# A change to a kernel

A Trainium2 kernel in raw Bass. Each change is traced through the code before it is run; then its result is given, and at the end why.

## The inputs

From the reference program:

~~~python
D_MODEL = 1024
BATCH = 1
SEQ = 256
DEPTH = 1
DEC_BATCH = 1
DEC_SEQ = 64
PAST_LEN = 512
CHUNK = 64
N_META = 16
N_HEADS = 8
N_KV = 2
Q_PER_KV = N_HEADS // N_KV
HEAD_DIM = 64
D_ATTN = N_HEADS * HEAD_DIM
D_KV = N_KV * HEAD_DIM
WINDOW = 128
WIN_CHUNKS = WINDOW // CHUNK
ROPE_DIM = HEAD_DIM // 4
ROPE_THETA = 500000.0
D_RNN = D_MODEL
N_RNN_BLOCKS = 8
RNN_BLOCK = D_RNN // N_RNN_BLOCKS
CONV_W = 4
LRU_C = 8.0
N_GROUPS = 4
EXPERTS_PER_GROUP = 4
N_EXPERTS = N_GROUPS * EXPERTS_PER_GROUP
TOP_K_INNER = 2
D_EXPERT = 512
ALPHA = (2 * DEPTH) ** 0.25
BETA = (8 * DEPTH) ** -0.25
LN_EPS = 1e-5
D_IN = D_ATTN + 2 * D_KV + 2 * D_RNN + 2 * D_MODEL
IN_SPLITS = (D_ATTN, D_ATTN + D_KV, D_ATTN + 2 * D_KV, D_ATTN + 2 * D_KV + D_RNN, D_ATTN + 2 * D_KV + 2 * D_RNN)
kernel_name = 'hybrid_swa_sink_rglru_hmoe_stream_step'
~~~

The reference program's inputs, by name, type and shape:

~~~text
x_prompt: float32 [1, 256, 1024]
x_sample: float32 [1, 64, 1024]
cache_meta_k: float32 [1, 1, 16, 2, 64]
cache_meta_v: float32 [1, 1, 16, 2, 64]
cache_win_k: float32 [1, 1, 128, 2, 64]
cache_win_v: float32 [1, 1, 128, 2, 64]
state_conv: float32 [1, 1, 3, 1024]
state_h: float32 [1, 1, 1024]
meta_tokens: float32 [16, 1024]
ln_in_g: float32 [1024]
ln_in_b: float32 [1024]
w_in: float32 [1, 1024, 4864]
b_gate: float32 [1, 2048]
attn_sinks: float32 [1, 8]
conv_w: float32 [1, 4, 1024]
conv_b: float32 [1, 1024]
w_rg_a: float32 [1, 8, 128, 128]
b_rg_a: float32 [1, 1024]
w_rg_x: float32 [1, 8, 128, 128]
b_rg_x: float32 [1, 1024]
lru_lambda: float32 [1, 1024]
w_branch_attn: float32 [1, 512, 1024]
w_branch_rnn: float32 [1, 1024, 1024]
w_out: float32 [1, 1024, 1024]
ln1_g: float32 [1, 1024]
ln1_b: float32 [1, 1024]
w_group: float32 [1, 1024, 4]
b_group: float32 [1, 4]
w_router: float32 [1, 1024, 4, 4]
b_router: float32 [1, 4, 4]
w_gate: float32 [1, 16, 1024, 512]
w_up: float32 [1, 16, 1024, 512]
w_down: float32 [1, 16, 512, 1024]
ln2_g: float32 [1, 1024]
ln2_b: float32 [1, 1024]
~~~

## The kernel

This version passes the check below. Parts that the changes do not touch are left out, as marked.

~~~python
from contextlib import ExitStack
import numpy as np
import concourse.bass as bass
from concourse import mybir
F32 = mybir.dt.float32
I32 = mybir.dt.int32
ALU = mybir.AluOpType
ACT = mybir.ActivationFunctionType
AX_X = mybir.AxisListType.X
P = 128
D = 1024
KD = D // P
SEQ, DEC, META = 256, 64, 16
NTOK = SEQ + DEC
NALL = NTOK + META
CHUNK, WIN = 64, 128
NH, NKV, HD = 8, 2, 64
# ... lines 18 to 21 left out
LRU_C = 8.0
# ... lines 23 to 28 left out
NE = NG * EPG
FE = 512
KF = FE // P
TILE_ROWS = (128, 128, DEC + META)
OUT_ROWS = (128, 128, DEC)
TP = META + SEQ
# ... lines 35 to 45 stand in the diff
NUNIT = 32
C_XR = QKV
C_GR = C_XR + D
C_GL = C_GR + D
def const_layout():
    cols, at = {}, 0
# ... lines 52 to 54 left out
        cols[name] = (at, at + n)
        at += n
    return cols, at
CC, NCONST = const_layout()
# ... lines 59 to 92 left out
NVEC = _at
class Ring:
    def __init__(self, banks, full, free, names):
        self.banks, self.full, self.free = banks, full, free
# ... lines 97 to 103 left out
    def claim(self, eng, name):
        _, free, n = self.sems(name)
        if n >= 1:
            eng.wait_ge(free, n)
        return self.bank(name)
    def arrived(self, eng, name):
        full, _, n = self.sems(name)
# ... lines 111 to 113 left out
        _, free, n = self.sems(name)
        eng.wait_ge(free, n + 1)
    def f_full(self, name):
        return self.sems(name)[0]
# ... lines 118 to 121 left out
        self.eng, self.sem, self.n = eng, sem, 0
# ... lines 123 to 128 left out
def wait_past(eng, sem, n):
    if not (isinstance(n, int) and n == 0):
        eng.wait_ge(sem, n)
# ... lines 132 to 136 left out
def chunk_blocks(c):
# ... lines 138 to 140 left out
    out, at, end = [], 0, off + hi - lo
    while at < end:
        out.append((at, min(P, end - at)))
        at += P
# ... lines 145 to 154 stand in the diff
        m += [("r", c), ("i", c)]
    gr = iter(range(KD))
# ... lines 157 to 161 left out
        for _ in range(GR_AFTER[c]):
            m.append(("gr", next(gr)))
    for mm in range(KD):
# ... lines 165 to 172 left out
def build(nc, t, outs):
    (y_prompt, y_sample, meta_k, meta_v, win_k, win_v, conv_p, h_p, new_k, new_v, conv_s, h_s) = outs
    with ExitStack() as ctx:
        def sb(name, shape, dt=F32):
            return ctx.enter_context(nc.sbuf_tensor(name, shape, dt))
        def sem(name):
            return ctx.enter_context(nc.semaphore(name))
        EXP = KD * FE + KD * FE + KF * D
        slots = sb("expert_slots", [P, 3 * EXP])
        NWORK = 3 * D + KD * (NALL + META) + 2 * KD * NTOK + 4 * NTOK + 160
        work = sb("work", [P, NWORK])
        const = sb("const", [P, NCONST])
# ... lines 185 to 191 stand in the diff
            def take(self, *dims):
                n = int(np.prod(dims))
                ap = self.t[:, self.at:self.at + n]
                self.at += n
                assert self.at <= self.end, (self.at, self.end)
                if len(dims) == 2:
                    ap = ap.rearrange("p (a b) -> p a b", b=dims[1])
                if len(dims) == 3:
                    ap = ap.rearrange("p (a b c) -> p a b c", b=dims[1], c=dims[2])
                return ap
        def cst(name):
            return const[:, CC[name][0]:CC[name][1]]
        ident, before, ones = cst("ident"), cst("before"), cst("ones")
# ... lines 205 to 222 left out
        w_gate = [slots[:, i * EXP:i * EXP + KD * FE].rearrange("p (k f) -> p k f", f=FE) for i in range(3)]
        w_up = [slots[:, i * EXP + KD * FE:i * EXP + 2 * KD * FE].rearrange("p (k f) -> p k f", f=FE)
                for i in range(3)]
        w_down = [slots[:, i * EXP + 2 * KD * FE:(i + 1) * EXP].rearrange("p (k f) -> p k f", f=D)
# ... lines 227 to 231 left out
        attnT = area.take(4, NTOK)
        merged = area.take(KD, NTOK)
        z1T = rnnT
# ... lines 235 to 243 stand in the diff
        yg = [[fin.take(D) for _ in range(2)] for _ in range(3)]
        sm = Area(small, 0, 900)
        vrow = sm.take(P)
# ... lines 247 to 255 left out
        sp4, nsp4 = sm.take(KD), sm.take(KD)
        sp_t = [sm.take(KD) for _ in range(6)]
# ... lines 258 to 274 left out
        count_e, ov, ov_end, base = (rt.take(NE) for _ in range(4))
        ov_cmp, ov_exp = rt.take(NOV, NE), rt.take(NOV)
        eps = cst("eps")
        def vc(name, i, n=1):
            return vcol[:, VEC[name][0] + i:VEC[name][0] + i + n]
        banks = [ctx.enter_context(nc.psum_tensor(f"bank{i}", [P, 512], F32)) for i in range(8)]
# ... lines 281 to 287 stand in the diff
        lam_ready, lam_exp, cols_ready = sem("lam_ready"), sem("lam_exp"), sem("cols_ready")
        x_in = [sem(f"x_in{j}") for j in range(3)]
        norm_in = sem("norm_in")
        vec_in = sem("vec_in")
# ... lines 292 to 309 left out
        gelu_sq, gelu_cube, gelu_tanh = [sem(f"gelu_{n}") for n in ("sq", "cube", "tanh")]
# ... lines 311 to 315 left out
        z1_out = sem("z1_out")
        lg_exp_in, lg_exp = sem("lg_exp_in"), sem("lg_exp")
# ... lines 318 to 341 stand in the diff
            elif u < U_RG:
                M.arrived(eng, ("xr", 2 * (u - U_XR) + 1))
# ... lines 344 to 351 left out
        def unit_loaded(eng, u):
# ... lines 353 to 355 left out
            eng.wait_ge(unit_in[u % RING], n)
        block = ctx.enter_context(nc.Block())
        @block.sync
        def _(sp):
            w_in = t["w_in"][0].rearrange("(k p) n -> p k n", p=P)
# ... lines 361 to 366 stand in the diff
            def unit(u):
                if u >= RING:
                    unit_consumed(sp, u - RING)
                dst, done = ring[u % RING], unit_in[u % RING]
                wide = dst.rearrange("p (k n) -> p k n", n=256)
                if u == U_RG:
                    half = dst.rearrange("p (w n e) -> p w n e", w=2, e=P)
                    sp.dma_start(half[:, 0], t["w_rg_a"][0].rearrange("n c e -> c n e")).then_inc(done, 16)
                    sp.dma_start(half[:, 1], t["w_rg_x"][0].rearrange("n c e -> c n e")).then_inc(done, 16)
                elif u < U_MERGE:
                    col = 256 * u if u < U_RG else C_GR + 256 * (u - U_GR)
                    sp.dma_start(wide, w_in[:, :, col:col + 256]).then_inc(done, 16)
                elif u < U_OUT:
                    mp, kind = divmod(u - U_MERGE, 4)
                    cols = slice(256 * mp, 256 * mp + 256)
                    if kind < 2:
                        col = C_GL + D * kind + 256 * mp
                        sp.dma_start(wide, w_in[:, :, col:col + 256]).then_inc(done, 16)
                    elif kind == 2:
                        for g in range(NKV):
                            src = w_pa[256 * g:256 * g + 256, cols].rearrange("(c d) n -> d c n", d=HD)
                            sp.dma_start(wide[HD * g:HD * g + HD, 0:4], src).then_inc(done, 16)
                    else:
                        sp.dma_start(wide, w_pr[:, cols].rearrange("(k p) n -> p k n", p=P)).then_inc(done, 16)
# ... lines 391 to 407 stand in the diff
            M.emptied(sp, ("PV", CHUNKS - 1))
            sp.wait_ge(tail_staged, 1)
            sp.wait_ge(kv_out, 16 * 6)
# ... lines 411 to 416 left out
            for u in range(NUNIT - RING, NUNIT):
                unit_consumed(sp, u)
# ... lines 419 to 435 stand in the diff
            sp.wait_ge(out_done, 48)
            sp.wait_ge(kv_out, 96)
# ... lines 438 to 444 stand in the diff
                pool.dma_start(vrow[a:b, :], src.rearrange(spec, p=P)).then_inc(vec_in, 16)
            for name, key in (("conv_b", "conv_b"), ("b_a", "b_rg_a"), ("b_x", "b_rg_x"), ("lam", "lru_lambda"),
                              ("b_gate", "b_gate")):
                a, b = VEC[name]
                pool.dma_start(vrow[a:b, :], t[key][0].rearrange("(c p) -> c p", p=P)).then_inc(vec_in, 16)
            a, b = VEC["state_h"]
            pool.dma_start(vrow[a:b, :], t["state_h"][0, 0].rearrange("(c p) -> c p", p=P)).then_inc(vec_in, 16)
            for h in range(2):
                src = t["attn_sinks"][0].rearrange("(c h) -> h c", h=2)[h:h + 1, :].to_broadcast([HD, 4])
                pool.dma_start(sink[HD * h:HD * h + HD, :], src, allow_slow_non_contiguous=True).then_inc(sink_in, 16)
            flat = "r h d -> r (h d)"
            pool.dma_start(kW, t["cache_win_k"][0, 0].rearrange(flat)).then_inc(cache_in, 16)
            pool.dma_start(vW, t["cache_win_v"][0, 0].rearrange(flat)).then_inc(cache_in, 16)
            pool.dma_start(kS[DEC:DEC + META, :], t["cache_meta_k"][0, 0].rearrange(flat)).then_inc(cache_in, 16)
# ... lines 459 to 471 stand in the diff
            for j in range(3):
                n = TILE_ROWS[j]
# ... lines 474 to 500 left out
            def gather(i, s):
                nc.gpsimd.indirect_dma_start(
                    out=xg[s][0:CAP, :], out_offset=None, in_=z1_dram[:, :],
                    in_offset=bass.IndirectOffsetOnAxis(ap=index_i[0:CAP, i:i + 1], axis=0)).then_inc(xg_in[s], 16)
            pool.wait_ge(route_done, 1)
            for i in range(NE):
                if i >= 3:
# ... lines 508 to 524 stand in the diff
                        out=yg[j][k][0:OUT_ROWS[j], :], out_offset=None, in_=y_dram[:, :],
                        in_offset=bass.IndirectOffsetOnAxis(ap=slot_i[0:OUT_ROWS[j], k, j:j + 1], axis=0))\
                        .then_inc(yg_in[j], 16)
# ... lines 528 to 536 stand in the diff
                    for k in range(4):
                        kk = 4 * h + k
                        mm = nc.tensor.transpose(b[:, k * P:k * P + n], rows[0:n, j, kk * P:kk * P + P], ident[0:n, 0:n])
                    mm.then_inc(S.f_full((kind, j, h)), 1)
# ... lines 541 to 544 left out
            for j in range(3):
# ... lines 546 to 548 left out
                for u in range(3):
# ... lines 550 to 552 left out
                    b = M.claim(pe, ("qkv", j, u))
                    for k in range(KD):
# ... lines 555 to 560 stand in the diff
                b = M.claim(pe, name)
                o = (c % 2) * P
                n = rhs(0).shape[-1]
                for k in range(kk):
                    mm = nc.tensor.matmul(b[:, 0:n], w[:, k, o:o + P], rhs(k), start=(k == 0), stop=(k == kk - 1))
                mm.then_inc(M.f_full(name), 1)
# ... lines 567 to 692 left out
            for i in range(3):
                mm = nc.tensor.matmul(b[:, NE * 3:NE * 4], ones, e_sum[:, i, :], start=(i == 0), stop=(i == 2))
            mm.then_inc(S.f_full("ranks"), 1)
            pe.wait_ge(selected, 1)
            b = S.claim(pe, "index")
            for k in range(2):
                for j in range(3):
                    mm = nc.tensor.matmul(b[0:CAP, 0:NITEM], rank_hot[:, k, CAP * j:CAP * j + CAP], item_hot[:, k, NITEM * j:NITEM * j + NITEM],
                                          start=(k == 0 and j == 0), stop=(k == 1 and j == 2))
            mm.then_inc(S.f_full("index"), 1)
# ... lines 703 to 752 stand in the diff
            step = Steps(act, act_step)
            run = nc.scalar.activation
            def norm_rows_load(g, b):
                for i, name in enumerate((g, b)):
                    row = t[name] if len(t[name].shape) == 2 else t[name].rearrange("(o d) -> o d", o=1)
                    act.dma_start(gb[:, i, :], row.to_broadcast([P, D])).then_inc(norm_in, 16)
            def deviation(i, j, n):
                act.wait_ge(var_ready, 3 * i + j + 1)
                run(rstd[0:n, j:j + 1], mv[0:n, j, 1:2], ACT.Sqrt, bias=eps[0:n, :], scale=1.0).then_inc(std_ready, 1)
            norm_rows_load("ln_in_g", "ln_in_b")
            act.wait_ge(const_in, 16)
            for j in range(3):
                deviation(0, j, TILE_ROWS[j])
            for j in range(3):
                n = TILE_ROWS[j]
                for h in range(2):
                    b = S.arrived(act, ("zT", j, h)).rearrange("p (k n) -> p k n", n=P)
                    if j == 2:
                        nc.scalar.copy(zT[:, 4 * h:4 * h + 4, 0:META], b[:, :, DEC:DEC + META])
                    at = META + P * j
                    nc.scalar.copy(zT[:, 4 * h:4 * h + 4, at:at + n], b[:, :, 0:n]).then_inc(S.f_free(("zT", j, h)), 1)
            act.wait_ge(lam_ready, 1)
            run(sp_t[1], sp_t[0], ACT.Exp, scale=-1.0).then_inc(lam_exp, 1)
            for j in range(3):
                n = TILE_ROWS[j]
                for u in range(3):
                    b = M.arrived(act, ("qkv", j, u))
                    if u < NKV:
                        dst = qkv[0:n, j, 0:NH * HD].rearrange("p (c g d) -> p g c d", g=NKV, d=HD)[:, u]
                        src = b[0:n, 0:256].rearrange("p (c d) -> p c d", d=HD)
                    else:
                        dst, src = qkv[0:n, j, NH * HD:QKV], b[0:n, 0:256]
                    nc.scalar.copy(dst, src).then_inc(M.f_free(("qkv", j, u)), 1)
            for c in range(KD):
                b = M.arrived(act, ("xr", c))
                nc.scalar.copy(xpad[:, c, GAP:GAP + TP], b[:, 0:TP])
                nc.scalar.copy(xpad[:, c, TP + 2 * GAP:XPAD], b[:, TP:NALL]).then_inc(M.f_free(("xr", c)), 1)
            for j in range(3):
                n = OUT_ROWS[j]
                b = M.arrived(act, ("QT", j)).rearrange("p (c x q) -> p x c q", c=4, q=CHUNK)
                for x in range(n // CHUNK):
                    cp = nc.scalar.copy(qT[:, 2 * j + x, :].rearrange("p (c q) -> p c q", q=CHUNK), b[:, x])
                cp.then_inc(M.f_free(("QT", j)), 1)
            b = M.arrived(act, "KT")
            nc.scalar.copy(kT, b[:, 0:NALL]).then_inc(M.f_free("KT"), 1)
            b = M.arrived(act, "KS")
            nc.scalar.copy(kTs, b[:, 0:WIN + DEC + META]).then_inc(M.f_free("KS"), 1)
# ... lines 800 to 863 left out
            turned(2)
# ... lines 865 to 893 stand in the diff
        def _(dve):
            step = Steps(dve, dve_step)
            V = nc.vector
            tt, stt, ts = V.tensor_tensor, V.scalar_tensor_tensor, V.tensor_scalar
            def alone(inst):
                step(inst)
                step.settle()
            def moments(j, n):
                for h in range(2):
                    step(V.bn_stats(stats[0:n, j, 6 * h:6 * h + 6], rows[0:n, j, 512 * h:512 * h + 512]))
                step.settle()
                V.bn_aggr(mv[0:n, j, :], stats[0:n, j, :]).then_inc(var_ready, 1)
            def normed(i, j, n):
                dve.wait_ge(std_ready, 3 * i + j + 1)
                alone(V.reciprocal(rstd[0:n, j:j + 1], rstd[0:n, j:j + 1]))
                dve.wait_ge(var_ready, 3 * i + j + 1)
                alone(ts(rows[0:n, j, :], rows[0:n, j, :], mv[0:n, j, 0:1], rstd[0:n, j:j + 1], ALU.subtract, ALU.mult))
                if j == 0:
# ... lines 912 to 922 stand in the diff
            alone(ts(sp_t[1], vc("lam", 0, KD), -1.0, None, ALU.mult))
            tt(sp_t[0], sp_t[1], vc("lam", 0, KD), ALU.max).then_inc(lam_ready, 1)
            step(ts(hba, vc("b_a", 0, KD), 0.5, None, ALU.mult))
            step(ts(hbx, vc("b_x", 0, KD), 0.5, None, ALU.mult))
            step(ts(hbg, vc("b_gate", 0, 2 * KD), 0.5, None, ALU.mult))
            step(V.memset(xpad[:, :, 0:GAP], 0.0))
            states = vc("state_conv", 0, GAP * KD).rearrange("p (j c) -> p c j", c=KD)
            step(V.tensor_copy(xpad[:, :, TP + GAP:TP + 2 * GAP], states))
            dve.wait_ge(lam_exp, 1)
            alone(ts(sp_t[2], sp_t[1], 2.0, None, ALU.add))
            alone(V.reciprocal(sp_t[2], sp_t[2]))
            alone(tt(sp_t[2], sp_t[2], sp_t[1], ALU.mult))
            alone(tt(sp_t[3], sp_t[2], sp_t[2], ALU.mult))
            alone(ts(sp_t[4], sp_t[3], 1.0 / 17, None, ALU.mult))
            for k in (15, 13, 11, 9, 7, 5, 3):
                alone(stt(sp_t[4], sp_t[4], 1.0 / k, sp_t[3], ALU.add, ALU.mult))
            alone(stt(sp_t[4], sp_t[4], 1.0, sp_t[2], ALU.add, ALU.mult))
            alone(ts(sp_t[5], vc("lam", 0, KD), -1.0, 0.0, ALU.mult, ALU.max))
            alone(stt(sp_t[5], sp_t[4], 2.0, sp_t[5], ALU.mult, ALU.add))
            alone(ts(sp4, sp_t[5], 0.5 * LRU_C, None, ALU.mult))
            ts(nsp4, sp_t[5], -0.5 * LRU_C, None, ALU.mult).then_inc(cols_ready, 1)
            rot = [gel[0][:, 80 * i:80 * i + 80].rearrange("p (h d) -> p h d", d=HALF) for i in range(4)]
            for j in range(3):
                n = TILE_ROWS[j]
                for u in range(3):
# ... lines 948 to 955 left out
                step(tt(x1, rot[0][0:n], rot[1][0:n], ALU.subtract))
                step.settle()
                tt(x2, rot[2][0:n], rot[3][0:n], ALU.add).then_inc(roped, 1)
                dve.wait_ge(roped, j + 1)
            for c in range(0, KD, 2):
                for q in (c, c + 1):
                    M.emptied(dve, ("xr", q))
                    step(ts(xc[:, q, :], xpad[:, q, 0:TW], vc("conv_w", q), vc("conv_b", q), ALU.mult, ALU.add))
# ... lines 964 to 1035 left out
                    .then_inc(rnn_made, 1)
            for k, at in ((0, TP), (1, XPAD - GAP)):
# ... lines 1038 to 1044 stand in the diff
                    b = M.arrived(dve, (proj, m))
                    stt(mtmp[m % 2][w], mtmp[m % 2][w], 1.0, b[:, 0:NTOK], ALU.add, ALU.mult)\
# ... lines 1047 to 1049 left out
                tt(merged[:, m, :], mtmp[m % 2][0], mtmp[m % 2][1], ALU.add).then_inc(merge_made, 1)
            b = S.arrived(dve, "tail")
            V.tensor_copy(stage_rows[0:64, :], b[0:64, 0:P]).then_inc(S.f_free("tail"), 1)
# ... lines 1053 to 1137 left out
            inst.then_inc(selected, 1)
            alone(tt(ov_cmp, bc(ov_end.unsqueeze(1), NOV, NE), bc(cst("iota_ov").unsqueeze(2), NOV, NE), ALU.is_le))
# ... lines 1140 to 1168 stand in the diff
                dve.wait_ge(yg_in[j], 32)
                for k in range(2):
# ... lines 1171 to 1194 left out
~~~

## The check

Each version is built for the chip and then run in the instruction-level simulator with its race detector on. The run must end, and the outputs must be finite and agree with the reference within bounds. A version can fail by a data race, a semaphore race, a deadlock, NaN or inf, wrong values, a read of memory that it has not written, or a refusal by the build. The simulator fills memory that was never written with NaN and refuses most reads of bytes that still belong to an earlier tile.

## Change 1, to the kernel above

~~~diff
--- before.py
+++ after.py
@@ -35,11 +35,13 @@
 GAP = CONVW - 1
 TW = TP + GAP + DEC
 XPAD = TW + GAP
-CAP = 80
+FIRST, REST = 64, 32
+CAP = FIRST + REST
 LEVELS = NTOK // CAP
-NOV = 2 * NTOK // (CAP + 1) if CAP else 0
-NOV = min(NOV, 8)
+NOV = 2 * NTOK // (CAP + 1)
 NITEM = NE + NOV
+W_COUNT, W_REST, W_BEFORE, W_TOTAL = NOV, NOV + 1, NOV + 1 + NE, NOV + 1 + 2 * NE
+NWORD = W_TOTAL + 1
 UNIT = KD * 256
 RING = 6
 U_QKV, U_XR, U_RG, U_GR, U_MERGE, U_OUT = 0, 3, 7, 8, 12, 28
@@ -145,10 +147,10 @@
     return out + [(end, META)]
 def pe_fills():
     m, s = [], []
-    s.append("vec")
     for j in range(3):
         s += [("zT", j, h) for h in range(2)]
         m += [("qkv", j, u) for u in range(3)]
+    s.append("vec")
     m += [("xr", c) for c in range(KD)]
     m += [("QT", j) for j in range(3)] + ["KT", "KS"]
     for c in range(KD):
@@ -185,7 +187,7 @@
         small = sb("small", [P, 900])
         index_i = sb("index_i", [P, NITEM], I32)
         slot_i = sb("slot_i", [P, 2, 3], I32)
-        ctrl_i = sb("ctrl_i", [P, NOV + 1], I32)
+        ctrl_i = sb("ctrl_i", [P, NWORD], I32)
         class Area:
             def __init__(self, tensor, base, end):
                 self.t, self.at, self.end = tensor, base, end
@@ -235,9 +237,9 @@
         ea = Area(work, 3 * D, NWORK)
         xg = [ea.take(D) for _ in range(3)]
         xT = [ea.take(KD, CAP) for _ in range(3)]
-        hT = [ea.take(KF, CAP) for _ in range(3)]
-        yo = [ea.take(D) for _ in range(3)]
-        htmp = [ea.take(CAP) for _ in range(KF)]
+        yo = [ea.take(512) for _ in range(3)]
+        th_a, hid_a, hT_a = ea.take(256), ea.take(256), ea.take(256)
+        th_b, hid_b, hT_b, yo_b = ea.take(P), ea.take(P), ea.take(P), ea.take(256)
         gb = sb("norm_rows", [P, 2, D])
         mtmp = [[gb[:, i, NTOK * w:NTOK * w + NTOK] for w in range(2)] for i in range(2)]
         fin = Area(slots, 0, 3 * EXP)
@@ -281,7 +283,7 @@
         names_m, names_s = pe_fills()
         M = Ring(banks[0:4], [sem(f"m_full{i}") for i in range(4)], [sem(f"m_free{i}") for i in range(4)], names_m)
         S = Ring(banks[4:8], [sem(f"s_full{i}") for i in range(4)], [sem(f"s_free{i}") for i in range(4)], names_s)
-        TB, HB, YB = banks[0:2], banks[2:4] + banks[6:8], banks[4:6]
+        TB, HB, TH, YB, BB = banks[0:2], banks[2:5], banks[5], banks[6], banks[7]
         z1_dram = nc.dram_tensor("z1_rows", [NTOK, D], F32, kind="Internal")
         y_dram = nc.dram_tensor("expert_rows", [NITEM * CAP, D], F32, kind="Internal")
         const_in = sem("const_in")
@@ -318,24 +320,31 @@
         chosen = sem("chosen")
         selected = sem("selected")
         route_done = sem("route_done")
-        zeroed, zero_out = sem("zeroed"), sem("zero_out")
+        zeroed = sem("zeroed")
         ctrl_done = sem("ctrl_done")
         rows_scaled2 = sem("rows_scaled2")
         g_in = [sem(f"gate_in{i}") for i in range(3)]
         u_in = [sem(f"up_in{i}") for i in range(3)]
         d_in = [sem(f"down_in{i}") for i in range(3)]
         xg_in = [sem(f"xg_in{i}") for i in range(3)]
-        xt_half = sem("xt_half")
-        hid_full = sem("hid_full")
-        hid_tanh = sem("hid_tanh")
-        hid_mul = sem("hid_mul")
-        hid_made = sem("hid_made")
-        y_full = sem("y_full")
-        y_made = sem("y_made")
+        xt_full, xt_made = sem("xt_full"), sem("xt_made")
+        ha_full, ha_tanh, ha_half, ha_made = [sem(f"ha_{n}") for n in ("full", "tanh", "half", "made")]
+        hta_full, hta_made = sem("hta_full"), sem("hta_made")
+        ya_full, ya_made = sem("ya_full"), sem("ya_made")
         y_out = [sem(f"y_out{i}") for i in range(3)]
-        xt_full = sem("xt_full")
+        hb_full, hb_tanh, hb_half, hb_made = [sem(f"hb_{n}") for n in ("full", "tanh", "half", "made")]
+        htb_full, htb_made = sem("htb_full"), sem("htb_made")
+        yb_full, yb_made, yb_out = sem("yb_full"), sem("yb_made"), sem("yb_out")
+        y_written = sem("y_written")
         yg_in = [sem(f"yg_in{j}") for j in range(3)]
         out_done = sem("out_done")
+        def word(eng, at, most):
+            return eng.value_load(ctrl_i[0:1, at:at + 1] if isinstance(at, int) else ctrl_i[0:1, bass.ds(at, 1)],
+                                  min_val=0, max_val=most)
+        def rest_words(eng, i):
+            return word(eng, i + W_REST, 1), word(eng, i + W_BEFORE, NE)
+        def overflow_words(eng):
+            return word(eng, W_COUNT, NOV), word(eng, W_TOTAL, NE)
         def unit_consumed(eng, u):
             if u < U_XR:
                 M.arrived(eng, ("qkv", 2, u))
@@ -361,6 +370,7 @@
             w_pa, w_pr, w_o = t["w_branch_attn"][0], t["w_branch_rnn"][0], t["w_out"][0]
             xp, xs = t["x_prompt"][0], t["x_sample"][0]
             sp.dma_start(rows[:, 0, :], xp[0:P, :]).then_inc(x_in[0], 16)
+            sp.dma_start(const[:], t["const"]).then_inc(const_in, 16)
             sp.dma_start(rows[:, 1, :], xp[P:2 * P, :]).then_inc(x_in[1], 16)
             sp.dma_start(rows[0:DEC, 2, :], xs).then_inc(x_in[2], 16)
             sp.dma_start(rows[DEC:DEC + META, 2, :], t["meta_tokens"]).then_inc(x_in[2], 16)
@@ -391,17 +401,17 @@
                 else:
                     c = 256 * (u - U_OUT)
                     sp.dma_start(wide, w_o[:, c:c + 256].rearrange("(k p) n -> p k n", p=P)).then_inc(done, 16)
+            def load_hidden(e, s):
+                src = (t["w_gate"][0, e:e + 1], t["w_up"][0, e:e + 1]) if isinstance(e, int) else \
+                    (t["w_gate"][0, bass.ds(e, 1)], t["w_up"][0, bass.ds(e, 1)])
+                sp.dma_start(w_gate[s], src[0].rearrange("o (k p) f -> p (o k) f", p=P)).then_inc(g_in[s], 16)
+                sp.dma_start(w_up[s], src[1].rearrange("o (k p) f -> p (o k) f", p=P)).then_inc(u_in[s], 16)
+            def load_down(e, s):
+                src = t["w_down"][0, e:e + 1] if isinstance(e, int) else t["w_down"][0, bass.ds(e, 1)]
+                sp.dma_start(w_down[s], src.rearrange("o (k p) f -> p (o k) f", p=P)).then_inc(d_in[s], 16)
             def expert(e, s):
-                sp.dma_start(w_gate[s], t["w_gate"][0, e].rearrange("(k p) f -> p k f", p=P)).then_inc(g_in[s], 16)
-                sp.dma_start(w_up[s], t["w_up"][0, e].rearrange("(k p) f -> p k f", p=P)).then_inc(u_in[s], 16)
-                sp.dma_start(w_down[s], t["w_down"][0, e].rearrange("(k p) f -> p k f", p=P)).then_inc(d_in[s], 16)
-            def expert_dyn(e, s):
-                sp.dma_start(w_gate[s], t["w_gate"][0, bass.ds(e, 1)].rearrange("o (k p) f -> p (o k) f", p=P))\
-                    .then_inc(g_in[s], 16)
-                sp.dma_start(w_up[s], t["w_up"][0, bass.ds(e, 1)].rearrange("o (k p) f -> p (o k) f", p=P))\
-                    .then_inc(u_in[s], 16)
-                sp.dma_start(w_down[s], t["w_down"][0, bass.ds(e, 1)].rearrange("o (k p) f -> p (o k) f", p=P))\
-                    .then_inc(d_in[s], 16)
+                load_hidden(e, s)
+                load_down(e, s)
             for u in range(U_MERGE + 8):
                 unit(u)
             sp.wait_ge(rnn_made, 4)
@@ -419,17 +429,22 @@
             expert(2, 2)
             with sp.Fori(1, NE // 3) as n:
                 for s in range(3):
-                    sp.wait_ge(y_full, 3 * n + (s - 2))
-                    expert_dyn(3 * n + s, s)
-            sp.wait_ge(y_full, NE - 3)
-            expert(NE - 1, 0)
+                    i = 3 * n + s
+                    sp.wait_ge(hta_full, i - 2)
+                    load_hidden(i, s)
+                    sp.wait_ge(ya_full, i - 2)
+                    load_down(i, s)
+            sp.wait_ge(hta_full, NE - 3)
+            load_hidden(NE - 1, 0)
+            sp.wait_ge(ya_full, NE - 3)
+            load_down(NE - 1, 0)
             sp.wait_ge(ctrl_done, 1)
-            count = sp.value_load(ctrl_i[0:1, NOV:NOV + 1], min_val=0, max_val=NOV)
+            count = sp.value_load(ctrl_i[0:1, W_COUNT:W_COUNT + 1], min_val=0, max_val=NOV)
             with sp.If(count > 0):
                 with sp.Fori(0, count) as v:
-                    sp.wait_ge(y_full, v + NE)
+                    sp.wait_ge(ya_full, v + NE)
                     e = sp.value_load(ctrl_i[0:1, bass.ds(v, 1)], min_val=0, max_val=NE - 1)
-                    expert_dyn(e, 1)
+                    expert(e, 1)
             for j, dst in enumerate((y_prompt[0, 0:P, :], y_prompt[0, P:SEQ, :], y_sample[0])):
                 sp.wait_ge(rows_ready, 7 + j)
                 sp.dma_start(dst, rows[0:OUT_ROWS[j], j, :]).then_inc(out_done, 16)
@@ -438,7 +453,6 @@
             sp.wait_ge(tail_out, 64)
         @block.gpsimd
         def _(pool):
-            pool.dma_start(const[:], t["const"]).then_inc(const_in, 16)
             for name, key, spec in (("conv_w", "conv_w", "j (c p) -> (j c) p"), ("state_conv", "state_conv", "j (c p) -> (j c) p")):
                 a, b = VEC[name]
                 src = t[key][0] if name == "conv_w" else t[key][0, 0]
@@ -459,13 +473,12 @@
             pool.dma_start(vS[DEC:DEC + META, :], t["cache_meta_v"][0, 0].rearrange(flat)).then_inc(cache_in, 16)
             nc.gpsimd.memset(merged[:, 0:4, :].rearrange("p k n -> p (k n)")[:, 0:D], 0.0).then_inc(zeroed, 1)
             pool.wait_ge(zeroed, 1)
-            left = NOV * CAP
-            while left:
-                n = min(left, 112)
-                at = NITEM * CAP - left
-                pool.dma_start(y_dram[at:at + n, :], merged[0:n, 0:4, :].rearrange("p k n -> p (k n)")[:, 0:D])\
-                    .then_inc(zero_out, 16)
-                left -= n
+            zeros = merged[0:REST, 0:4, :].rearrange("p k n -> p (k n)")[:, 0:D]
+            for i in range(NE):
+                pool.dma_start(y_dram[CAP * i + FIRST:CAP * (i + 1), :], zeros).then_inc(yb_out, 16)
+            zeros = merged[0:CAP, 0:4, :].rearrange("p k n -> p (k n)")[:, 0:D]
+            for i in range(NE, NITEM):
+                pool.dma_start(y_dram[CAP * i:CAP * (i + 1), :], zeros).then_inc(yb_out, 16)
             for j in range(3):
                 for h in range(2):
                     S.emptied(pool, ("zT", j, h))
@@ -508,17 +521,12 @@
                     pool.wait_ge(xt_full, i - 2)
                 gather(i, i % 3)
             pool.wait_ge(ctrl_done, 1)
-            count = pool.value_load(ctrl_i[0:1, NOV:NOV + 1], min_val=0, max_val=NOV)
+            count = pool.value_load(ctrl_i[0:1, W_COUNT:W_COUNT + 1], min_val=0, max_val=NOV)
             for v in range(NOV):
                 with pool.If(count > v):
                     pool.wait_ge(xt_full, NE + v)
                     gather(NE + v, 1)
-            pool.wait_ge(zero_out, 16 * -(-NOV * CAP // 112))
-            for s in range(3):
-                pool.wait_ge(y_out[s], 16 * len(range(s, NE, 3)))
-            for v in range(NOV):
-                with pool.If(count > v):
-                    pool.wait_ge(y_out[1], 16 * (len(range(1, NE, 3)) + v + 1))
+            pool.wait_ge(y_written, 1)
             for j in range(3):
                 for k in range(2):
                     nc.gpsimd.indirect_dma_start(
@@ -528,9 +536,6 @@
         @block.tensor
         def _(pe):
             pe.wait_ge(const_in, 16)
-            pe.wait_ge(vec_in, 128)
-            b = S.claim(pe, "vec")
-            nc.tensor.transpose(b[:, 0:NVEC], vrow[0:NVEC, :], ident[0:NVEC, 0:NVEC]).then_inc(S.f_full("vec"), 1)
             def transpose_rows(kind, j, n):
                 for h in range(2):
                     b = S.claim(pe, (kind, j, h))
@@ -555,6 +560,9 @@
                         mm = nc.tensor.matmul(b[0:n, 0:256], zT[:, k, META + P * j:META + P * j + n], w[:, k, :],
                                               start=(k == 0), stop=(k == KD - 1))
                     mm.then_inc(M.f_full(("qkv", j, u)), 1)
+            pe.wait_ge(vec_in, 128)
+            b = S.claim(pe, "vec")
+            nc.tensor.transpose(b[:, 0:NVEC], vrow[0:NVEC, :], ident[0:NVEC, 0:NVEC]).then_inc(S.f_full("vec"), 1)
             def chan(u, c, name, rhs, kk):
                 unit_loaded(pe, u)
                 w = ring[u % RING].rearrange("p (k n) -> p k n", n=256)
@@ -703,50 +711,76 @@
             pe.wait_ge(route_done, 1)
             def turn(i, s, n):
                 pe.wait_ge(xg_in[s], 16 * (n + 1))
-                wait_past(pe, xt_half, 2 * i)
+                wait_past(pe, xt_made, i)
                 for h in range(2):
                     for k in range(4):
                         mm = nc.tensor.transpose(TB[h][:, k * CAP:k * CAP + CAP], xg[s][0:CAP, P * (4 * h + k):P * (4 * h + k) + P],
                                                  ident[0:CAP, 0:CAP])
                 mm.then_inc(xt_full, 1)
+            def tiles(bank, cols, lhsT, rhs, kk, m):
+                for k in range(kk):
+                    for j in range(P // m):
+                        mm = nc.tensor.matmul(bank[m * j:m * j + m, cols], lhsT(k), rhs(k, j), start=(k == 0), stop=(k == kk - 1))
+                return mm
             def hidden(i, s, n):
-                pe.wait_ge(xt_half, 2 * (i + 1))
+                pe.wait_ge(xt_made, i + 1)
                 pe.wait_ge(g_in[s], 16 * (n + 1))
+                tiles(HB[s], slice(0, 256), lambda k: xT[s][:, k, 0:FIRST],
+                      lambda k, j: w_gate[s][:, k, 256 * j:256 * j + 256], KD, FIRST)
                 pe.wait_ge(u_in[s], 16 * (n + 1))
-                wait_past(pe, hid_made, KF * i)
-                for m in range(KF):
-                    for q, w in enumerate((w_gate[s], w_up[s])):
-                        for k in range(KD):
-                            mm = nc.tensor.matmul(HB[m][:, CAP * q:CAP * q + CAP], w[:, k, P * m:P * m + P], xT[s][:, k, :],
-                                                  start=(k == 0), stop=(k == KD - 1))
-                    mm.then_inc(hid_full, 1)
+                tiles(HB[s], slice(256, 512), lambda k: xT[s][:, k, 0:FIRST],
+                      lambda k, j: w_up[s][:, k, 256 * j:256 * j + 256], KD, FIRST).then_inc(ha_full, 1)
             def down(i, s, n):
                 pe.wait_ge(d_in[s], 16 * (n + 1))
-                wait_past(pe, y_made, 2 * i)
-                for k in range(KF):
-                    pe.wait_ge(hid_made, KF * i + k + 1)
-                    for h in range(2):
-                        mm = nc.tensor.matmul(YB[h][0:CAP, :], hT[s][:, k, :], w_down[s][:, k, 512 * h:512 * h + 512],
-                                              start=(k == 0), stop=(k == KF - 1))
-                mm.then_inc(y_full, 1)
-            turn(0, 0, 0)
-            def round_of(n):
+                pe.wait_ge(hta_made, i + 1)
+                wait_past(pe, ya_made, i)
+                tiles(YB, slice(0, 512), lambda k: hT_a[:, P * (k % 2) + FIRST * (k // 2):P * (k % 2) + FIRST * (k // 2) + FIRST],
+                      lambda k, j: w_down[s][:, k, 512 * j:512 * j + 512], KF, FIRST).then_inc(ya_full, 1)
+            def turn_hidden(i):
+                pe.wait_ge(ha_made, i + 1)
+                for h in range(2):
+                    mm = nc.tensor.transpose(TH[:, P * h:P * h + P], hid_a[:, P * h:P * h + P], ident)
+                mm.then_inc(hta_full, 1)
+            def rest(s, n, b):
+                tiles(BB, slice(0, P), lambda k: xT[s][:, k, FIRST:CAP], lambda k, j: w_gate[s][:, k, P * j:P * j + P], KD, REST)
+                tiles(BB, slice(P, 2 * P), lambda k: xT[s][:, k, FIRST:CAP], lambda k, j: w_up[s][:, k, P * j:P * j + P], KD, REST)\
+                    .then_inc(hb_full, 1)
+                pe.wait_ge(hb_made, b + 1)
+                nc.tensor.transpose(BB[:, 2 * P:3 * P], hid_b, ident).then_inc(htb_full, 1)
+                pe.wait_ge(d_in[s], 16 * (n + 1))
+                pe.wait_ge(htb_made, b + 1)
+                tiles(BB, slice(0, 256), lambda k: hT_b[:, REST * k:REST * k + REST],
+                      lambda k, j: w_down[s][:, k, 256 * j:256 * j + 256], KF, REST).then_inc(yb_full, 1)
+            def maybe_rest(i, s, n):
+                has, b = rest_words(pe, i)
+                with pe.If(has > 0):
+                    rest(s, n, b)
+            pe.wait_ge(ctrl_done, 1)
+            def round_of(n, first):
                 for s in range(3):
                     i = 3 * n + s
                     hidden(i, s, n)
+                    if not (first and s == 0):
+                        down(i - 1, (s - 1) % 3, n if s else n - 1)
                     turn(i + 1, (s + 1) % 3, n + (s + 1) // 3)
-                    down(i, s, n)
-            round_of(0)
+                    maybe_rest(i, s, n)
+                    turn_hidden(i)
+            turn(0, 0, 0)
+            round_of(0, True)
             with pe.Fori(1, NE // 3) as n:
-                round_of(n)
+                round_of(n, False)
             hidden(NE - 1, 0, NE // 3)
+            down(NE - 2, 2, NE // 3 - 1)
+            maybe_rest(NE - 1, 0, NE // 3)
+            turn_hidden(NE - 1)
             down(NE - 1, 0, NE // 3)
-            pe.wait_ge(ctrl_done, 1)
-            count = pe.value_load(ctrl_i[0:1, NOV:NOV + 1], min_val=0, max_val=NOV)
+            count, total = overflow_words(pe)
             with pe.If(count > 0):
                 with pe.Fori(0, count) as v:
                     turn(v + NE, 1, v + NE // 3)
                     hidden(v + NE, 1, v + NE // 3)
+                    rest(1, v + NE // 3, total + v)
+                    turn_hidden(v + NE)
                     down(v + NE, 1, v + NE // 3)
         @block.scalar
         def _(act):
@@ -865,29 +899,61 @@
             norm_rows_load("ln2_g", "ln2_b")
             act.wait_ge(lg_exp_in, 1)
             run(exo, exi, ACT.Exp).then_inc(lg_exp, 1)
-            def item(i, s, n):
-                for m in range(KF):
-                    act.wait_ge(hid_full, KF * i + (m + 1))
-                    run(htmp[m], HB[m][:, 0:CAP], ACT.Tanh, scale=0.5).then_inc(hid_tanh, 1)
-                act.wait_ge(y_full, i + 1)
-                wait_past(act, y_out[s], 16 * n)
-                for h in range(2):
-                    nc.scalar.copy(yo[s][0:CAP, 512 * h:512 * h + 512], YB[h][0:CAP, :]).then_inc(y_made, 1)
-                act.wait_ge(y_made, 2 * i + 2)
-                dst = y_dram[i * CAP:(i + 1) * CAP, :] if isinstance(i, int) else y_dram[bass.ds(i * CAP, CAP), :]
-                act.dma_start(dst, yo[s][0:CAP, :]).then_inc(y_out[s], 16)
+            def gate_tanh(i, s):
+                act.wait_ge(ha_full, i + 1)
+                run(th_a, HB[s][:, 0:256], ACT.Tanh, scale=0.5).then_inc(ha_tanh, 1)
+            def rows_out(i, s, n):
+                act.wait_ge(ya_full, i + 1)
+                wait_past(act, y_out[s], 32 * n)
+                nc.scalar.copy(yo[s], YB[:, :]).then_inc(ya_made, 1)
+                act.wait_ge(ya_made, i + 1)
+                for h in range(2):
+                    cols = slice(512 * h, 512 * h + 512)
+                    dst = y_dram[i * CAP:i * CAP + FIRST, cols] if isinstance(i, int) else \
+                        y_dram[bass.ds(i * CAP, FIRST), cols]
+                    act.dma_start(dst, yo[s][FIRST * h:FIRST * h + FIRST, :]).then_inc(y_out[s], 16)
+            def rest(i, b):
+                act.wait_ge(hb_full, b + 1)
+                run(th_b, BB[:, 0:P], ACT.Tanh, scale=0.5).then_inc(hb_tanh, 1)
+                act.wait_ge(yb_full, b + 1)
+                act.wait_ge(yb_out, 16 * NITEM + 64 * b)
+                nc.scalar.copy(yo_b, BB[:, 0:256]).then_inc(yb_made, 1)
+                act.wait_ge(yb_made, b + 1)
+                for j in range(4):
+                    cols = slice(256 * j, 256 * j + 256)
+                    dst = y_dram[i * CAP + FIRST:(i + 1) * CAP, cols] if isinstance(i, int) else \
+                        y_dram[bass.ds(i * CAP + FIRST, REST), cols]
+                    act.dma_start(dst, yo_b[REST * j:REST * j + REST, :]).then_inc(yb_out, 16)
+            def maybe_rest(i):
+                has, b = rest_words(act, i)
+                with act.If(has > 0):
+                    rest(i, b)
             act.wait_ge(route_done, 1)
-            for s in range(3):
-                item(s, s, 0)
+            def round_of(n, first):
+                for s in range(3):
+                    i = 3 * n + s
+                    gate_tanh(i, s)
+                    if not (first and s == 0):
+                        rows_out(i - 1, (s - 1) % 3, n if s else n - 1)
+                    maybe_rest(i)
+            round_of(0, True)
             with act.Fori(1, NE // 3) as n:
-                for s in range(3):
-                    item(3 * n + s, s, n)
-            item(NE - 1, 0, NE // 3)
-            act.wait_ge(ctrl_done, 1)
-            count = act.value_load(ctrl_i[0:1, NOV:NOV + 1], min_val=0, max_val=NOV)
+                round_of(n, False)
+            gate_tanh(NE - 1, 0)
+            rows_out(NE - 2, 2, NE // 3 - 1)
+            maybe_rest(NE - 1)
+            rows_out(NE - 1, 0, NE // 3)
+            count, total = overflow_words(act)
             with act.If(count > 0):
                 with act.Fori(0, count) as v:
-                    item(v + NE, 1, v + NE // 3)
+                    gate_tanh(v + NE, 1)
+                    rest(v + NE, total + v)
+                    rows_out(v + NE, 1, v + NE // 3)
+            act.wait_ge(y_out[0], 32 * (NE // 3 + 1))
+            act.wait_ge(y_out[2], 32 * (NE // 3))
+            act.wait_ge(y_out[1], 32 * (count + NE // 3))
+            act.wait_ge(yb_out, 16 * NITEM + 64 * (count + total))
+            nc.scalar.copy(th_a[:, 0:1], ident[:, 0:1]).then_inc(y_written, 1)
             for j in range(3):
                 deviation(2, j, OUT_ROWS[j])
         @block.vector
@@ -912,11 +978,12 @@
                     dve.wait_ge(norm_in, 32 * (i + 1))
                 alone(tt(rows[0:n, j, :], rows[0:n, j, :], gb[0:n, 0, :], ALU.mult))
                 tt(rows[0:n, j, :], rows[0:n, j, :], gb[0:n, 1, :], ALU.add).then_inc(rows_ready, 1)
-            for j in range(3):
-                dve.wait_ge(x_in[j], 16 if j < 2 else 32)
-                moments(j, TILE_ROWS[j])
-            for j in range(3):
-                normed(0, j, TILE_ROWS[j])
+            for j in range(4):
+                if j < 3:
+                    dve.wait_ge(x_in[j], 16 if j < 2 else 32)
+                    moments(j, TILE_ROWS[j])
+                if j > 0:
+                    normed(0, j - 1, TILE_ROWS[j - 1])
             b = S.arrived(dve, "vec")
             V.tensor_copy(vcol, b[:, 0:NVEC]).then_inc(S.f_free("vec"), 1)
             S.emptied(dve, "vec")
@@ -1038,7 +1105,7 @@
                 V.tensor_copy(stage[:, 24 * k:24 * k + 24].rearrange("p (j c) -> p c j", c=KD), xpad[:, :, at:at + GAP])
             V.tensor_copy(stage[:, 48:56], gate_i[:, :, TP - 1])
             V.tensor_copy(stage[:, 56:64], gate_i[:, :, TW - 1]).then_inc(tail_staged, 1)
-            dve.wait_ge(zero_out, 16 * -(-NOV * CAP // 112))
+            dve.wait_ge(yb_out, 16 * NITEM)
             for m in range(KD):
                 for w, (gate, proj) in enumerate((("ga", "pa"), ("gr_gate", "pr"))):
                     M.emptied(dve, (gate, m))
@@ -1140,29 +1207,59 @@
             alone(V.tensor_reduce(ov_exp, ov_cmp, AX_X, ALU.add))
             alone(ts(ov_exp, ov_exp, float(NE - 1), None, ALU.min))
             step(V.tensor_copy(ctrl_i[:, 0:NOV], ov_exp))
-            V.tensor_copy(ctrl_i[:, NOV:NOV + 1], ov_end[:, NE - 1:NE]).then_inc(ctrl_done, 1)
+            step(V.tensor_copy(ctrl_i[:, W_COUNT:W_REST], ov_end[:, NE - 1:NE]))
+            alone(ts(ov, count_e, float(FIRST), None, ALU.is_gt))
+            alone(V.tensor_tensor_scan(ov_end, ones[:, 0:NE], ov, 0.0, ALU.mult, ALU.add))
+            step(V.tensor_copy(ctrl_i[:, W_REST:W_BEFORE], ov))
+            step(V.tensor_copy(ctrl_i[:, W_TOTAL:NWORD], ov_end[:, NE - 1:NE]))
+            tt(ctrl_i[:, W_BEFORE:W_TOTAL], ov_end, ov, ALU.subtract).then_inc(ctrl_done, 1)
             dve.wait_ge(ctrl_done, 1)
             b = S.arrived(dve, "index")
             V.tensor_copy(index_i[0:CAP, :], b[0:CAP, 0:NITEM]).then_inc(route_done, 1)
             dve.wait_ge(route_done, 1)
-            def item(i, s):
+            def columns(i, s):
                 dve.wait_ge(xt_full, i + 1)
                 for h in range(2):
-                    V.tensor_copy(xT[s][:, 4 * h:4 * h + 4, :], TB[h][:, 0:4 * CAP].rearrange("p (k c) -> p k c", c=CAP))\
-                        .then_inc(xt_half, 1)
-                for m in range(KF):
-                    dve.wait_ge(hid_tanh, KF * i + (m + 1))
-                    stt(htmp[m], htmp[m], 1.0, HB[m][:, 0:CAP], ALU.add, ALU.mult).then_inc(hid_mul, 1)
-                    dve.wait_ge(hid_mul, KF * i + (m + 1))
-                    stt(hT[s][:, m, :], htmp[m], 0.5, HB[m][:, CAP:2 * CAP], ALU.mult, ALU.mult).then_inc(hid_made, 1)
+                    cp = V.tensor_copy(xT[s][:, 4 * h:4 * h + 4, :], TB[h][:, 0:4 * CAP].rearrange("p (k c) -> p k c", c=CAP))
+                cp.then_inc(xt_made, 1)
+            def silu(i, th, out, gate, up, tanh, half, made):
+                dve.wait_ge(tanh, i + 1)
+                stt(th, th, 1.0, gate, ALU.add, ALU.mult).then_inc(half, 1)
+                dve.wait_ge(half, i + 1)
+                stt(out, th, 0.5, up, ALU.mult, ALU.mult).then_inc(made, 1)
+            def silu_first(i, s):
+                silu(i, th_a, hid_a, HB[s][:, 0:256], HB[s][:, 256:512], ha_tanh, ha_half, ha_made)
+            def hidden_columns(i):
+                dve.wait_ge(hta_full, i + 1)
+                V.tensor_copy(hT_a, TH[:, 0:256]).then_inc(hta_made, 1)
+            def rest(b):
+                silu(b, th_b, hid_b, BB[:, 0:P], BB[:, P:2 * P], hb_tanh, hb_half, hb_made)
+                dve.wait_ge(htb_full, b + 1)
+                V.tensor_copy(hT_b, BB[:, 2 * P:3 * P]).then_inc(htb_made, 1)
+            def maybe_rest(i):
+                has, b = rest_words(dve, i)
+                with dve.If(has > 0):
+                    rest(b)
+            columns(0, 0)
+            def round_of(n):
+                for s in range(3):
+                    i = 3 * n + s
+                    silu_first(i, s)
+                    columns(i + 1, (s + 1) % 3)
+                    maybe_rest(i)
+                    hidden_columns(i)
             with dve.Fori(0, NE // 3) as n:
-                for s in range(3):
-                    item(3 * n + s, s)
-            item(NE - 1, 0)
-            count = dve.value_load(ctrl_i[0:1, NOV:NOV + 1], min_val=0, max_val=NOV)
+                round_of(n)
+            silu_first(NE - 1, 0)
+            maybe_rest(NE - 1)
+            hidden_columns(NE - 1)
+            count, total = overflow_words(dve)
             with dve.If(count > 0):
                 with dve.Fori(0, count) as v:
-                    item(v + NE, 1)
+                    columns(v + NE, 1)
+                    silu_first(v + NE, 1)
+                    rest(total + v)
+                    hidden_columns(v + NE)
             dve.wait_ge(rows_scaled2, 3)
             for j in range(3):
                 n = OUT_ROWS[j]
~~~

### Trace

1. The diff, in order.
- Constants: CAP 80 to 96 (FIRST 64, REST 32), NOV 7 to 6, NITEM 23 to 22; control words W_COUNT=6, W_REST=7, W_BEFORE=23, W_TOTAL=39, NWORD=40.
- `pe_fills`: "vec" moves from first to seventh name of S.
- `ctrl_i` becomes [P, 40]; new `ea` buffers; banks renamed TB 0-1, HB 2-4, TH 5, YB 6, BB 7.
- Semaphores: `zero_out`, `xt_half`, `hid_*`, `y_full`, `y_made` go; `xt_made`, `ha_*`, `hta_*`, `ya_*`, `hb_*`, `htb_*`, `yb_*`, `y_written` come. Helpers `word`, `rest_words`, `overflow_words`.
- SP: loads `const`; expert loads split into hidden and down.
- Pool: the `const` load goes; zero rows are written to every item's rest; `y_written` replaces the output waits.
- PE: the "vec" transpose moves after the qkv loop; the expert pipeline is rewritten.
- ACT: the expert part is rewritten and `y_written` is incremented at its end. Its early part has no hunk.
- DVE: moments and normed interleave; the `zero_out` wait becomes `yb_out`; more control words; the expert part is rewritten.

2. Space in `work`. NWORK = 3072 + 8*352 + 16*320 + 1280 + 160 = 12448, so `ea` has 9376 columns. New takes: xg 3072, xT 3*768 = 2304, yo 1536, three of 256 = 768, three of 128 plus 256 = 640. Total 8320. `take`'s assert closes this one. The routing area's takes with CAP are left out.

3. `const` on SP. `sp.dma_start(const[:], t["const"]).then_inc(const_in, 16)` is the only increment. PE and ACT still open with `wait_ge(const_in, 16)`, so their reads of ident and eps follow the load.

4. DVE's opening loop. j=0: moments(0). j=1: moments(1), then normed(0), which waits std_ready >= 1. j=3: normed(2) only. Could the interleaving cycle with ACT? `deviation(0, 0, ...)` needs var_ready >= 1, already posted by moments(0); deviation 1 needs 2, posted before normed(0). normed(2) waits 3, also posted in time. normed(0) also needs `norm_in` 32, issued by ACT before its deviations. No cycle here.

5. The S ring with "vec" seventh. With four banks, names 0 to 5 are the zT halves and "vec" is number 6, third bank, second use. Its claim waits for that bank's first use, ("zT",1,0), to be freed. ACT frees it in its zT loop. The ring order agrees with PE's issue order, as zT now precedes "vec" in both.

6. Who depends on "vec"? DVE, after normed, runs:
`b = S.arrived(dve, "vec")`, then `V.tensor_copy(vcol, b[:, 0:NVEC])`, then reads `vc("lam", 0, KD)` and ends with `tt(sp_t[0], ...).then_inc(lam_ready, 1)`.
So lam_ready becomes 1 only after PE's vec transpose.
ACT, in lines with no hunk, runs its zT copies, then `act.wait_ge(lam_ready, 1)`, then the Exp, and only then the loop `b = M.arrived(act, ("qkv", j, u))` with `nc.scalar.copy(dst, src).then_inc(M.f_free(("qkv", j, u)), 1)`.
Hence no qkv bank is freed until vec has been transposed. In the old order PE did vec first, so ACT could pass.

7. Can PE reach the vec transpose in the new order? The inserted `pe.wait_ge(vec_in, 128)` and transpose sit at function-body indentation, after both `for j` and `for u`. PE must therefore finish nine qkv fills first.
M is `Ring(banks[0:4], ...)`, and names_m begins with the nine qkv names. `claim` does `if n >= 1: eng.wait_ge(free, n)`.
Fills by hand:
- (0,0) bank 0, (0,1) bank 1, (0,2) bank 2, (1,0) bank 3: n = 0, no wait.
- (1,1): index 4, bank 0 again, n = 1, waits m_free0 >= 1.
The increment of m_free0 is ACT's copy of ("qkv",0,0).
The body of `sems` is left out. However, nine fills in four banks must reuse a bank by the fifth fill, and M's full/free semaphores are one per bank, so the count follows from the printed constructor and `claim`.

8. Question: is there another way out of the cycle? It reads:
- PE at the claim of ("qkv",1,1) waits for ACT's release of ("qkv",0,0).
- ACT at `wait_ge(lam_ready, 1)` waits for DVE.
- DVE at `S.arrived(dve, "vec")` waits for PE's transpose.
- That transpose comes after the claim in PE's own stream.
lam_ready has one printed increment. The qkv copies are on ACT alone. Each engine runs one instruction stream in its own order; the Trainium skill's architecture overview gives each its own program counter with semaphores between engines. PE's look-ahead, by the skill's TensorE page, only pulls LDWEIGHTS forward, while MATMULs stay in program order, so the transpose cannot pass the stalled claim. No data value changes this, as no branch is involved.
Where the zT transposes stand (lines 541 to 544, left out) does not matter: if ACT were still waiting for a zT half, it would be earlier yet in its stream. The cycle is certain.

9. The remaining places, briefly. Zero writes: yb_out gets NE + NOV = 22 increments of 16 = 352, and DVE waits `16 * NITEM` = 352 before writing merged over the zeros; the sum matches. ACT's rest adds 64 per use and waits 352 + 64b, which matches four DMAs each.

10. Item loop. PE's turn(i+1) waits xt_made i+1, DVE's columns(i). HB[s] is rewritten at item i+3; before it PE's turn_hidden(i) has waited ha_made i+1, which is after DVE's last read of HB[s]. YB is rewritten after ya_made i. TH is read by DVE under hta_full; before the next turn_hidden, down(i) has waited hta_made i+1. hT_a is rewritten only after hta_full i+2, whose PE increment follows down(i) in program order. BB: the next hb starts after ACT's copy only if something orders it.

11. That last one followed: a rest for b+1 writes BB after rest b's `yb_full`, while ACT reads it with `nc.scalar.copy(yo_b, BB[:, 0:256])`. PE's next rest follows hidden(i+1), then turn_hidden of item i, which need no yb_made by themselves. However hidden(i+1) precedes down(i), and maybe_rest(i+1) comes after `down(i)` and `turn(i+2)`. turn(i+2) waits xt_made i+2 from DVE columns(i+1), and DVE reaches columns(i+1) after silu_first(i), so neither proves ACT finished item i's rest. In the next round, though, DVE's columns(i+2) follows silu_first(i+1), which waits ha_tanh i+2; ACT posts that after maybe_rest(i). PE's maybe_rest(i+1) comes before the turn that waits on columns(i+2), so the order is not shown through this chain. This is at most a possible second fault, and it lies far after the start-up cycle.

12. Weighing. The cycle of steps 6 to 8 stands in start-up, before routing, and occurs on every schedule. The possible BB overlap of step 11 would come only after route_done, which is never reached. The forecast is a hang with PE at the fifth qkv fill, ACT at lam_ready and DVE at "vec".

Verdict before the run: it deadlocks (chance of passing: 3 in 100).

### Result

The version deadlocked.

~~~text
DeadlockException: Deadlock detected!
simulate(): machine quiescent with 64 timeline(s) still parked — deadlock:
  core 0 I-291: parked on SemWait { wait: SyncWait { sync_type: semaphore, id: 104, ant_name: Some("m_free0"), wait_mode: sem_ge_imm, wait_value: Some(3), wait_reg: None }, receive_overhead_ns: 8 }
  core 0 I-2934: parked on SemWait { wait: SyncWait { sync_type: semaphore, id: 117, ant_name: Some("lam_ready"), wait_mode: sem_ge_imm, wait_value: Some(1), wait_reg: None }, receive_overhead_ns: 8 }
  core 0 I-3862: parked on SemWait { wait: SyncWait { sync_type: semaphore, id: 110, ant_name: Some("s_full2"), wait_mode: sem_ge_imm, wait_value: Some(2), wait_reg: None }, receive_overhead_ns: 7 }
[cut]
~~~

## Trying a fix

Steps 6 to 8 found it: `lam_ready` 1 is ACT's wait, `s_full2` 2 is DVE's for "vec". `m_free0` 3 is no fifth-fill claim, which needs 1; likely a left-out `emptied` of ("qkv",2,2). The transpose must precede that fifth claim, still behind zT.

~~~diff
--- before.py
+++ after.py
@@ -556,4 +556,8 @@
                         unit_loaded(pe, u)
                     w = ring[u].rearrange("p (k n) -> p k n", n=256)
+                    if (j, u) == (1, 1):
+                        pe.wait_ge(vec_in, 128)
+                        b = S.claim(pe, "vec")
+                        nc.tensor.transpose(b[:, 0:NVEC], vrow[0:NVEC, :], ident[0:NVEC, 0:NVEC]).then_inc(S.f_full("vec"), 1)
                     b = M.claim(pe, ("qkv", j, u))
                     for k in range(KD):
@@ -561,7 +565,4 @@
                                               start=(k == 0), stop=(k == KD - 1))
                     mm.then_inc(M.f_full(("qkv", j, u)), 1)
-            pe.wait_ge(vec_in, 128)
-            b = S.claim(pe, "vec")
-            nc.tensor.transpose(b[:, 0:NVEC], vrow[0:NVEC, :], ident[0:NVEC, 0:NVEC]).then_inc(S.f_full("vec"), 1)
             def chan(u, c, name, rhs, kk):
                 unit_loaded(pe, u)
~~~

Four qkv fills need no release, so PE reaches the transpose. Its claim waits only for ("zT",1,0), which ACT frees before `lam_ready`. The old kernel's fifth claim already needed every zT copy, so "vec" stays seventh in S. Counts and space do not change. The chief risk is the hidden expert part: two successive rests leave ACT's read of BB unordered against PE's next write, as step 11 suspects, if the routing makes such a pair. Chance of passing: 72 in 100.

The patched version stopped with an error in the simulator.

~~~text
RuntimeError: Attempt to update semaphore #200 yb_out but it's being used by a software dma
~~~

### A second try, on top of the first

The first fault is gone: the run ends on no parked wait, but on one that it hid. `yb_out` is incremented by Pool's 22 zero writes, which are software DMAs, and by ACT's four writes per rest. The simulator refuses the second kind of update on a semaphore that a software DMA uses; the update refused is likely ACT's. Step 9 checked only the sums. Pool needs a semaphore of its own, waited for by DVE at 352. ACT's count then starts at 0, so rest b has landed at 64 * (b + 1); waiting there covers both the reuse of `yo_b` and `y_written`. Step 11's order is also missing: two successive rests let PE write BB with nothing showing that ACT's copy ended. A PE wait for `yb_made` supplies it.

~~~diff
--- before.py
+++ after.py
@@ -321,5 +321,5 @@
         selected = sem("selected")
         route_done = sem("route_done")
-        zeroed = sem("zeroed")
+        zeroed, zero_out = sem("zeroed"), sem("zero_out")
         ctrl_done = sem("ctrl_done")
         rows_scaled2 = sem("rows_scaled2")
@@ -476,8 +476,8 @@
             zeros = merged[0:REST, 0:4, :].rearrange("p k n -> p (k n)")[:, 0:D]
             for i in range(NE):
-                pool.dma_start(y_dram[CAP * i + FIRST:CAP * (i + 1), :], zeros).then_inc(yb_out, 16)
+                pool.dma_start(y_dram[CAP * i + FIRST:CAP * (i + 1), :], zeros).then_inc(zero_out, 16)
             zeros = merged[0:CAP, 0:4, :].rearrange("p k n -> p (k n)")[:, 0:D]
             for i in range(NE, NITEM):
-                pool.dma_start(y_dram[CAP * i:CAP * (i + 1), :], zeros).then_inc(yb_out, 16)
+                pool.dma_start(y_dram[CAP * i:CAP * (i + 1), :], zeros).then_inc(zero_out, 16)
             for j in range(3):
                 for h in range(2):
@@ -753,4 +753,5 @@
                 tiles(BB, slice(0, 256), lambda k: hT_b[:, REST * k:REST * k + REST],
                       lambda k, j: w_down[s][:, k, 256 * j:256 * j + 256], KF, REST).then_inc(yb_full, 1)
+                pe.wait_ge(yb_made, b + 1)
             def maybe_rest(i, s, n):
                 has, b = rest_words(pe, i)
@@ -918,5 +919,4 @@
                 run(th_b, BB[:, 0:P], ACT.Tanh, scale=0.5).then_inc(hb_tanh, 1)
                 act.wait_ge(yb_full, b + 1)
-                act.wait_ge(yb_out, 16 * NITEM + 64 * b)
                 nc.scalar.copy(yo_b, BB[:, 0:256]).then_inc(yb_made, 1)
                 act.wait_ge(yb_made, b + 1)
@@ -926,4 +926,5 @@
                         y_dram[bass.ds(i * CAP + FIRST, REST), cols]
                     act.dma_start(dst, yo_b[REST * j:REST * j + REST, :]).then_inc(yb_out, 16)
+                act.wait_ge(yb_out, 64 * (b + 1))
             def maybe_rest(i):
                 has, b = rest_words(act, i)
@@ -954,5 +955,4 @@
             act.wait_ge(y_out[2], 32 * (NE // 3))
             act.wait_ge(y_out[1], 32 * (count + NE // 3))
-            act.wait_ge(yb_out, 16 * NITEM + 64 * (count + total))
             nc.scalar.copy(th_a[:, 0:1], ident[:, 0:1]).then_inc(y_written, 1)
             for j in range(3):
@@ -1107,5 +1107,5 @@
             V.tensor_copy(stage[:, 48:56], gate_i[:, :, TP - 1])
             V.tensor_copy(stage[:, 56:64], gate_i[:, :, TW - 1]).then_inc(tail_staged, 1)
-            dve.wait_ge(yb_out, 16 * NITEM)
+            dve.wait_ge(zero_out, 16 * NITEM)
             for m in range(KD):
                 for w, (gate, proj) in enumerate((("ga", "pa"), ("gr_gate", "pr"))):
~~~

Each of the two semaphores now has one kind of DMA behind it: 22 times 16 on `zero_out`, 64 per rest on `yb_out`. The zero writes stay ahead of ACT's, since DVE waits for them long before `route_done`. PE's new wait needs only ACT's copy, which depends on `yb_full` and earlier output, so no cycle arises. The build must find one more semaphore. A further fault hidden in the expert part remains the main risk. Chance of passing: 77 in 100.

The patched version passed the check.

The patched version passed, so both messages are answered; it was not run on a chip. It removes the cycle, and the split of `yb_out` removes what the simulator refused; no run shows that a chip would go wrong at that semaphore. "vec" stays behind zT but no longer follows all nine qkv fills. Waiting at each rest's end orders more than reuse of `yo_b` needs, and PE's wait for `yb_made` stands earlier than its next write of BB. Moving ACT's `lam_ready` wait below its qkv copies could also break the cycle. PE's BB wait was not tested alone.

## Why change 1 failed

The deciding rule of the deadlock is in the code: each engine runs its stream in order, and a wait needs its increment. Before the change the same ACT order was safe, because PE transposed "vec" ahead of every qkv claim. A chip would hang too (not run); the Trainium skill's page on debugging hangs lists unsatisfiable semaphore waits as a cause.

The second fault stood behind it. Its rule is the simulator's: its message refuses an update of a semaphore that a software DMA is using. That the refused update was ACT's, of another kind than Pool's, is inferred from the code and from the patch that passed. Before the change the zero writes had `zero_out` to themselves, and ACT's output DMAs counted on `y_out`. The change put both kinds on `yb_out`.

The trace in hindsight. The forecast of a deadlock was right. Steps 6 to 8 decided it, by the real cause. Recounted: 12448 and 9376 columns, 8320 taken, "vec" at index 6, the fifth fill on bank 0 at n = 1, 22 increments making 352.

The first result settles the cycle. The PE position in step 12 is not in the printed part of the message.

Step 9 matched the counts on `yb_out` but did not ask which kinds of DMA raise it. The second fault lay there.

Step 11's doubt was sound as to order: in the failing version no printed wait orders ACT's `nc.scalar.copy(yo_b, BB[:, 0:256])` before PE's rest of the next item. The patched version supplies the wait. Step 11 names `turn_hidden` of item i after hidden(i+1); PE issues it before, which leaves the doubt as it was.

Step 7 rested on the left-out body of `sems`, step 5 partly on left-out zT lines.

To carry over. When one engine's instruction is moved behind a loop that claims ring banks, find who frees those banks and check whether that engine first waits, even through a third engine, for the moved instruction. When a semaphore takes over another's work, check which kinds of DMA raise it as well as the sum.
